# A change to a kernel

A Trainium2 kernel in raw Bass. Each change is traced through the code before it is run; then its result is given, and at the end why.

## The inputs

From the reference program:

~~~python
D_MODEL = 1024
BATCH = 1
SEQ = 512
DEPTH = 1
HEAD_DIM = 64
A_HEADS = 8
A_Q_RANK = 256
A_V_LATENT = 128
IDX_HEADS = 8
IDX_DIM = 64
B_HEADS = 8
D_FF = 2816
MAX_TOPK = 256
Q_BLOCK = 128
ROPE_THETA = 10000.0
EPS = 1e-6
A_WIDTH = A_HEADS * HEAD_DIM
B_WIDTH = B_HEADS * HEAD_DIM
IN_SPLITS = (A_Q_RANK, HEAD_DIM, A_V_LATENT, IDX_DIM, IDX_HEADS,
             B_WIDTH, B_WIDTH, B_WIDTH, D_MODEL, D_MODEL)
IN_COLS = sum(IN_SPLITS)
CHUNK = 64
D_MIX = D_MODEL
M_HEADS = 4
M_WIDTH = D_MIX // 2
M_HEAD_DIM = M_WIDTH // M_HEADS
CONV_WIDTH = 4
A_HEADS_2 = 4
A_WIDTH_2 = D_MIX - M_WIDTH
A_HEAD_DIM = A_WIDTH_2 // A_HEADS_2
A_QK_DIM = A_HEAD_DIM // 2
IN_SIZES = (2 * M_WIDTH, M_WIDTH, M_WIDTH, M_HEADS, M_HEADS, A_WIDTH_2, A_WIDTH_2, A_WIDTH_2)
IN_COLS_2 = sum(IN_SIZES)
IN_SPLITS_2 = tuple(int(s) for s in np.cumsum(IN_SIZES)[:-1])
N_GROUPS = 4
EXPERTS_PER_GROUP = 8
N_EXPERTS = N_GROUPS * EXPERTS_PER_GROUP
TOP_K = 2
D_EXPERT = D_MODEL // 2
def setup_inputs(seed=0):
    out = dict(first_inputs(seed))
    for name, value in second_inputs(seed + 1).items():
        if name != "x":
            out[name + "_2"] = value
    return out
def setup_inputs(seed=0):
    import zlib
    import numpy as np
    out = dict(_drawn_inputs(seed))
    spreads = {}
    factors = {'g_cq': 3.033,
     'g_q_a': 5.344,
     'g_k_a': 6.546,
     'g_ffn2': 3.176,
     'norm1_w_2': 2.833,
     'b_igate_2': 64.0,
     'conv_b_2': 37.592,
     'm_norm_w_2': 40.44,
     'q_norm_w_2': 5.538,
     'k_norm_w_2': 5.764,
     'lambda_k1_2': 64.0,
     'a_norm_w_2': 33.112,
     'b_group_2': 29.056,
     'b_expert_2': 39.336,
     'norm2_w_2': 8.0}
    for name, (base, spread) in spreads.items():
        noise = np.random.default_rng([zlib.crc32(name.encode()), seed]).standard_normal(out[name].shape)
        drawn = base * np.exp(spread * noise) if base else spread * noise
        out[name] = __import__('jax').numpy.asarray(drawn.astype(out[name].dtype))
    for name, factor in factors.items():
        out[name] = (out[name] * factor).astype(out[name].dtype)
    return out
~~~

## The kernel

This version passes the check below. Parts that the changes do not touch are left out, as marked.

~~~python
import collections
import contextlib
import functools
import itertools
import numpy as np
import concourse.bass as bass
from concourse import mybir
F32 = mybir.dt.float32
F32R = mybir.dt.float32r
I32 = mybir.dt.int32
ALU = mybir.AluOpType
ACT = mybir.ActivationFunctionType
# ... lines 13 to 17 left out
NSTAGE, NSPLIT, AHEAD = 5, 4, 2
NB = 32
BLK = 64
# ... lines 21 to 26 left out
    at = 0
# ... lines 28 to 64 left out
class Step:
    def __init__(self, kind, **what):
        self.kind = kind
        self.key = self.unit = self.bank = self.y = self.gain = None
        self.n = self.m = self.k = self.i = 0
        for name in what:
            object.__setattr__(self, name, what[name])
class Use:
    def __init__(self, t, before, at):
        self.t, self.before, self.at = t, before, at
# ... lines 75 to 77 left out
    def take(self, until):
        t, before, at = self.slots.popleft()
        self.slots.append([t, until, at])
        return Use(t, before, at)
class Banks:
    def __init__(self, tiles):
        self.t, self.until, self.turn = tiles, [None] * len(tiles), 0
    def take(self, until, n=None):
        if n is None:
            n = self.turn = (self.turn + 1) % len(self.t)
        before, self.until[n] = self.until[n], until
        return Use(self.t[n], before, n)
class Unit:
    pass
class Counts:
    OWN = {"w_hi": "weights_high", "w_lo": "weights_low"}
    def __init__(self, nc, ctx):
        self.nc, self.ctx = nc, ctx
        self.sems, self.n, self.at, self.real, self.engine = {}, {}, {}, False, None
# ... lines 97 to 100 left out
    def did(self, stream, *key, by=1):
        name = stream if by == 16 else self.OWN.get(stream, self.engine)
        n = self.n[name] = self.n.get(name, 0) + by
        if not self.real:
            assert (stream,) + key not in self.at, (stream, key)
            self.at[(stream,) + key] = name, n
        assert self.at[(stream,) + key] == (name, n)
        return self.sem(name), by
    def after(self, stream, *key):
        if not self.real:
            return None, 1
        name, n = self.at[(stream,) + key]
        return self.sem(name), n
class Nothing:
    def then_inc(self, sem, by):
        return self
# ... lines 117 to 119 left out
    def wait_ge(self, sem, value):
        if self.e is not None and self.passed.get(id(sem), 0) < value:
            self.passed[id(sem)] = value
            self.e.wait_ge(sem, value)
# ... lines 124 to 159 left out
def build(nc, A, out):
    with contextlib.ExitStack() as ctx:
        counts = Counts(nc, ctx)
        did, after = counts.did, counts.after
# ... lines 164 to 172 left out
        def pair(shape, name="t"):
            return sb(shape, F32R, name + "H"), sb(shape, F32R, name + "L")
        def twice(size, name):
            at = place[0]
            t = sb([128, size], F32, name)
            return t, nc.alloc_sbuf_tensor_at(name + "L", [128, size], F32R, offset=at)
        def ring(n, shape, name):
            return Ring([sb(shape, F32, name) for _ in range(n)])
        banks = Banks([ctx.enter_context(nc.psum_tensor(f"bank{i}", [128, 512], F32)) for i in range(8)])
# ... lines 182 to 213 left out
        def wcols(name, c0, n, k0=0, K=8):
            v = A[name].rearrange("(k p) n -> p k n", p=128)
            return v[:, k0:k0 + K, c0:c0 + n]
        stages, highs = Ring(stage), Ring(wH)
        units = []
        ahead = [AHEAD]
        def unit(parts, k, n, until, whole=False):
            u = Unit()
            u.i, u.parts, u.size, u.ahead, u.inner, u.whole = len(units), parts, k * n, ahead[0], False, whole
            assert u.size <= CAP
            u.raw = stages.take(until)
            if whole:
                u.F = u.raw.t[0][:, 0:u.size].rearrange("p (k n) -> p k n", k=k)
                units.append(u)
                return u
            u.high = highs.take(until)
            u.H = u.high.t[:, 0:u.size].rearrange("p (k n) -> p k n", k=k)
            u.L = u.raw.t[1][:, 0:u.size].rearrange("p (k n) -> p k n", k=k)
            units.append(u)
            return u
        def dense(steps, key, parts, K, act, until, ready=None, n=None):
            s = Step("dense", key=key, K=K, act=act, ready=ready)
            s.unit = unit([(0, parts)], K, 128, ("mm",) + key)
# ... lines 237 to 239 left out
        def rows(steps, name, part, n, act, until, kk, b4=None):
            s = Step("rows", key=(name,), n=n, act=act, k=kk)
            s.unit = unit([(0, part(kk))], 2, n, ("mm", name, kk))
# ... lines 243 to 253 left out
        class Chunk:
# ... lines 255 to 265 left out
            def turn(self, steps, n=None):
# ... lines 267 to 274 left out
        def ffn(gate, up, down, gain, nxt):
# ... lines 276 to 279 left out
            for half in range(2):
                for m in range(11):
# ... lines 282 to 285 left out
                    s.bg = dense(steps, ("gate",) + key, wcols(gate, c0, 128), 8, h, ("gate_r",) + key, "norm" if first else None)
# ... lines 287 to 290 left out
                    s.bu = dense(steps, ("up",) + key, wcols(up, c0, 128), 8, h, ("up_r",) + key)
# ... lines 292 to 300 left out
                for m in range(8):
                    key = (gain, half, m)
                    s = Step("down", key=key, gain=gain, i=half, m=m, hid=hid)
                    while len(chunks) < 11 * m + 11:
                        c, n = len(chunks), min(8, 88 - len(chunks))
                        parts = []
                        for m2 in range(c // 11, (c + n - 1) // 11 + 1):
                            k0, k1 = max(0, c - 11 * m2), min(11, c + n - 11 * m2)
                            parts.append(((11 * m2 + k0 - c) * 128, wcols(down, m2 * 128, 128, half * 11 + k0, k1 - k0)))
                        u = unit(parts, n, 128, ("mm", "down", gain, half, (c + n - 1) // 11))
# ... lines 311 to 317 left out
                    steps.append(Step("ahead", unit=s.chunks[10][0]))
# ... lines 319 to 324 left out
        def mixer1():
# ... lines 326 to 329 left out
            M.yb = yb = pair([128, 4, 512], "yb")
# ... lines 331 to 341 left out
            M.ya = ya = pair([128, 4, 512], "ya")
# ... lines 343 to 360 left out
            M.PT, pr, M.ol = pair([128, 4, 4, 128], "PT"), ring(4, [128, 512], "p"), pair([128, 512], "ol")
# ... lines 362 to 366 left out
            high = itertools.cycle((4, 5, 6, 7))
            filled, left = [0], []
            def gate(n=None):
                g = filled[0]
                filled[0] += 1
                b = dense(steps, ("gt", g), wcols("w_in", 2056 + 1024 * (g % 2) + (g // 2) * 128, 128), 8, h, ("gt", g), None, n)
                left.append(Step("gate", n=g, bank=b, gt=gts.take(("gst%d" % (g % 2), g))))
# ... lines 374 to 381 left out
            def score(i, half, where):
                for hd in range(4 * half, 4 * half + 4, 2):
                    add(Step("score", i=i, n=hd, banks=[banks.take(("srelu", i, hd + e), next(where)) for e in range(2)],
# ... lines 385 to 392 left out
            for m in range(2):
                bcq.append(dense(steps, ("cq", m), wcols("w_in", m * 128, 128), 8, h, ("cqf", m), "norm" if m == 0 else None, 4 + m))
# ... lines 395 to 403 left out
            zb, qi, qa, b3s, probs, P = {}, {}, {}, {}, {}, Unit()
            jobs = [(i, g, hh) for i in range(4) for g in range(2) for hh in range(4)]
            low4 = itertools.cycle((0, 1, 2, 3, 4, 5))
            def project(name, m):
                b = dense(steps, (name, m), wcols({"qi": "w_q_idx", "qa": "w_uq_a"}[name], m * 128, 128, 0, 2), 2, cq, ("cy", name, m), ("cqn", 1), next(high))
# ... lines 409 to 412 left out
            def qk(c, which, n):
                b = dense(steps, ("qk", c, which), wcols("w_in", (520, 1032)[which] + c * 128, 128), 8, h, ("qkf", c, which), None, n)
                left.append(Step("split_qk", n=c, k=which, bank=b, y=gts.take(("qk", c, which)), held=("mm", "b1", 2 * c - 1) if c else ("sc", 3, 7)))
            def vb_rows(kk):
                ROWS["vb"] = rows(steps, "vb", lambda k2: wcols("w_in", 1544, 512, 2 * k2, 2), 512, h, "vb", kk, ROWS.get("vb"))
            def vw_rows(kk):
                ROWS["vw"] = rows(steps, "vw", lambda k2: wcols("w_vw", 0, 136, 2 * k2, 2), 136, h, "va", kk, ROWS.get("vw"))
            def project_ki():
                P.ki = rope_chunk("ki", None, dense(steps, ("ki",), wcols("w_k2", 128, 128), 8, h, ("cy", "ki"), None, 7), times="g_mix")
            def project_ka():
                P.ka = rope_chunk("ka", None, dense(steps, ("ka",), wcols("w_k2", 0, 128), 8, h, ("cy", "ka"), None, 7), "blk64", "g_k_a", times="g_mix")
            def cq_norm():
                s = Step("cq_norm", sq=cn.sq, bank=banks.take(("cqln",), 5))
                s.rr, s.y = tiles[1].take(("cqy", 1)), [tiles[2].take(("cqn", k)) for k in range(2)]
                add(s)
            def b1(hd):
                zb[hd] = [banks.take(("bexp", hd, j), 3 * (hd % 2) + j) for j in range(3)]
                add(Step("b1", n=hd, z=zb[hd]))
            def part(kind, hd):
                add(Step(kind, n=hd, z=zb[hd]))
            def b3(hd):
                b3s[hd] = banks.take(("yb", hd), 3 * (hd % 2))
                add(Step("b3", n=hd, bank=b3s[hd]))
            def b3_split(hd):
                add(Step("b3_split", n=hd, bank=b3s[hd]))
# ... lines 438 to 454 stand in the diff
            P.ki.copy(steps)
            cq_norm()
            vw_rows(1)
            vw_rows(2)
            vw_rows(3)
            P.ki.turn(steps, 6)
            add(Step("split_va", banks=ROWS["vw"]))
            project("qi", 0)
            qi[0].copy(steps)
            project_ka()
            vb_rows(0)
            project("qi", 1)
            P.ka.copy(steps)
            P.ka.norm(steps, next(high))
            qi[1].copy(steps)
            project("qi", 2)
            qi[0].turn(steps, next(high))
            project("qi", 3)
            add(Step("split_wuv"))
            P.ka.turn(steps, next(high))
# ... lines 475 to 477 left out
            qi[1].turn(steps, next(high))
            project("qa", 0)
            qi[2].turn(steps, next(high))
            vb_rows(2)
            qa[0].copy(steps)
            qi[3].turn(steps, next(high))
            project("qa", 1)
            qa[1].copy(steps)
            qa[0].norm(steps, next(high))
            vb_rows(3)
            score(1, 0, high)
            qa[0].turn(steps, next(high))
# ... lines 490 to 492 left out
            qa[1].norm(steps, next(high))
            project("qa", 2)
            qa[2].copy(steps)
            qa[1].turn(steps, next(high))
            score(2, 0, high)
            qa[2].norm(steps, next(high))
# ... lines 499 to 501 left out
            qa[2].turn(steps, next(high))
            score(3, 0, low4)
            qa[3].norm(steps, next(low4))
            qk(0, 0, 6)
            topk(1)
            qa[3].turn(steps, next(low4))
# ... lines 508 to 512 left out
            gate(5)
# ... lines 514 to 520 left out
            gate(6)
            gate(7)
# ... lines 523 to 547 left out
            gate(6)
# ... lines 549 to 554 left out
            gate(7)
# ... lines 556 to 581 left out
            gate(6)
            part("b1_split", 4)
            gate(7)
# ... lines 585 to 607 left out
            gate(6)
# ... lines 609 to 615 left out
            gate(7)
# ... lines 617 to 625 left out
            gate(6)
# ... lines 627 to 631 left out
            gate(7)
            b3_split(6)
            part("b2_exp", 7)
            evict()
            topk(1)
            part("b2_split", 7)
            part("b2", 7)
            gate(6)
            evict()
            topk(2)
            b3(7)
            topk(2)
            gate()
            b3_split(7)
            evict()
# ... lines 647 to 672 stand in the diff
            expand(1)
            logits(7)
            values(2)
            turn_p(6)
            logits(8)
            turn_p(7)
            logits(9)
            expand(2)
            values(3)
            logits(10)
            turn_p(8)
            turn_p(9)
            expand(3)
            logits(11)
            logits(12)
            turn_p(10)
            values(4)
            turn_p(11)
            logits(13)
            logits(14)
            turn_p(12)
            expand(4)
            values(5)
            turn_p(13)
            logits(15)
            turn_p(14)
            values(6)
            turn_p(15)
# ... lines 701 to 707 stand in the diff
                loaded[n] = s.sg
                add(s)
# ... lines 710 to 717 stand in the diff
                    load_gate(2 * m + 4)
                    load_gate(2 * m + 5)
                add(Step("split_mg", m=m, mt=s.mt))
            for m in range(8):
                b = dense(steps, ("wo", m), wcols("w_out", m * 128, 128), 8, mg, ("x", "mix1", m))
                if m == 0:
                    first = steps.pop()
                    continue
                if m == 1:
                    second = steps.pop()
                    add(Step("dense_pair", pair=(first, second)))
                    add(Step("add_x", key=("mix1", 0), bank=first.bank, m=0, by=None, ready=("mm", "wo", 0)))
                    operand(steps, "g_ffn2", 0, ("x", "mix1", 0))
                add(Step("add_x", key=("mix1", m), bank=b, m=m, by=None, ready=("mm", "wo", m)))
                operand(steps, "g_ffn2", m, ("x", "mix1", m))
            return steps, M
        def mixer2():
# ... lines 735 to 759 left out
            def conv(m, n):
                convs[m] = dense(steps, ("conv", m), wcols("w_in_2", m * 128, 128), 8, h, ("craw", m), None, n)
# ... lines 762 to 769 left out
            def out_gate(hd, n):
                b = dense(steps, ("so", hd), wcols("w_in_2", 1536 + hd * 128, 128), 8, h, ("sor", hd), None, n)
# ... lines 772 to 778 left out
            def rows_of(name, c0, kk, b4):
                rows(steps, name, lambda k2: wcols("w_in_2", c0, 512, 2 * k2, 2), 512, h, name, kk, b4)
            proj, chunks = {}, {}
            def project(hd, which, n=None):
                proj[hd, which] = dense(steps, ("aqk", hd, which), wcols("w_in_2", (2056, 2568)[which] + hd * 128, 128), 8, h, ("cy", "aqk", hd, which), None, n)
# ... lines 784 to 815 left out
            P = Unit()
            P.mv = P.av = None
            def project_if():
                P.b_if = dense(steps, ("if",), wcols("w_if", 0, 128), 8, h, ("fr", 0), "norm", 4)
# ... lines 820 to 930 left out
            chunks[0, 0].turn(steps)
# ... lines 932 to 935 left out
            chunks[0, 1].turn(steps)
# ... lines 937 to 949 left out
            probs, outs = {}, [0]
            def add_out(m, half, src, ready):
                b = dense(steps, ("w2o", half, m), wcols("w_out_2", m * 128, 128, 4 * half, 4), 4, src, ("x", ("mixh", "mix2")[half], m), ready)
                left.append(Step("add_x", key=(("mixh", "mix2")[half], m), bank=b, m=m, by=None, ready=("mm", "w2o", half, m)))
            def fill():
                add_out(outs[0], 0, hm, ("hm", 3))
                outs[0] += 1
            def turn(n):
                add(Step("turn_a", n=n, bank=banks.take(("dpt", n)), p=probs[n]))
            def values(hd):
# ... lines 960 to 966 left out
            def logits(n):
# ... lines 968 to 970 left out
                probs[n] = s.p0
# ... lines 972 to 977 left out
            chunks[1, 0].turn(steps)
# ... lines 979 to 982 left out
            turn(0)
            chunks[1, 1].turn(steps)
            turn(1)
# ... lines 986 to 991 left out
            turn(2)
            turn(3)
# ... lines 994 to 997 left out
            chunks[2, 0].turn(steps)
            chunks[2, 1].norm(steps)
            logits(6)
            chunks[2, 1].turn(steps)
            values(0)
            logits(7)
            turn(4)
            turn(5)
# ... lines 1006 to 1011 left out
            turn(6)
            turn(7)
# ... lines 1014 to 1018 left out
            chunks[3, 0].turn(steps)
            chunks[3, 1].norm(steps)
            turn(8)
            chunks[3, 1].turn(steps)
            values(1)
            logits(11)
            turn(9)
            logits(12)
            fill()
            turn(10)
            evict()
            logits(13)
            turn(11)
            fill()
            logits(14)
            turn(12)
            evict()
            values(2)
            logits(15)
            turn(13)
            finish(1)
            turn(14)
            fill()
            turn(15)
# ... lines 1043 to 1045 left out
            values(3)
# ... lines 1047 to 1049 left out
            for m in range(8):
                if m == 2:
                    for n in reversed(range(NMOE + NLOW)):
                        t = [nc.alloc_sbuf_tensor_at(f"stage_moe{n}{part}", [128, 1024], dt, offset=moe_low + 4096 * n) for part, dt in (("", F32), ("L", F32R))]
# ... lines 1054 to 1060 left out
            assert outs[0] == 8
            return steps, M
        NGR = 3
        def moe():
# ... lines 1065 to 1092 left out
            b = dense(steps, ("router",), wcols("w_r", 0, 128), 8, h, ("lgT",), "norm")
# ... lines 1094 to 1130 left out
            def weights(src, k, n, until):
                u = Unit()
                u.i, u.parts, u.size, u.ahead, u.inner, u.whole = len(units), [(0, src)], k * n, ahead[0], False, True
# ... lines 1134 to 1234 left out
        def pe_program(pe):
            def mm3(o, a, b, start, stop, skip=False):
                pe.matmul(o, a[0], b[0], start=start, stop=False, skip_group_check=skip)
                pe.matmul(o, a[0], b[1], start=False, stop=False, skip_group_check=skip)
                return pe.matmul(o, a[1], b[0], start=False, stop=stop, skip_group_check=skip)
# ... lines 1240 to 1246 left out
            def free(use):
                if use.before:
                    pe.wait_ge(*after(*use.before))
            def dense(s):
                u, o = s.unit, s.bank.t
                pe.wait_ge(*after("w_lo", u.i))
# ... lines 1253 to 1255 left out
                for k in range(s.K):
# ... lines 1257 to 1260 left out
                    t = mm3(o[:, :], (u.H[:, k, :], u.L[:, k, :]), (s.act[0][:, k, :], s.act[1][:, k, :]), k == 0, k == s.K - 1)
                t.then_inc(*did("mm", *s.key))
            def dense_pair(s):
                for d, k0, k1 in ((0, 0, 7), (1, 0, 7), (0, 7, 8), (1, 7, 8)):
                    g = s.pair[d]
                    if k0 == 0:
                        pe.wait_ge(*after("w_lo", g.unit.i))
                        free(g.bank)
                    for k in range(k0, k1):
                        pe.wait_ge(*after("mg", k))
                        t = mm3(g.bank.t[:, :], (g.unit.H[:, k, :], g.unit.L[:, k, :]), (g.act[0][:, k, :], g.act[1][:, k, :]), k == 0, k == g.K - 1)
                    if k1 == 8:
                        t.then_inc(*did("mm", *g.key))
            def down(s):
                free(s.bank)
                for k, (u, j) in enumerate(s.chunks):
                    pe.wait_ge(*after("w_lo", u.i))
                    if s.m == 0:
                        pe.wait_ge(*after("hid", s.gain, s.i, k))
                    t = mm3(s.bank.t[:, :], (u.H[:, j, :], u.L[:, j, :]), (s.hid[0][:, k, :], s.hid[1][:, k, :]), k == 0, k == 10)
# ... lines 1281 to 1292 left out
            def rows(s):
                u = s.unit
                pe.wait_ge(*after("w_lo", u.i))
                for tt in range(4):
                    if s.k == 0:
                        free(s.banks[tt])
                    for j in range(2):
                        k = 2 * s.k + j
                        t = mm3(s.banks[tt].t[:, 0:s.n], (s.act[0][:, k, tt * 128:(tt + 1) * 128], s.act[1][:, k, tt * 128:(tt + 1) * 128]),
                                (u.H[:, j, :], u.L[:, j, :]), k == 0, k == 7)
# ... lines 1303 to 1312 left out
            def ffn_stage(steps):
                for s in steps:
# ... lines 1315 to 1318 left out
                    elif s.kind == "dense":
                        dense(s)
# ... lines 1321 to 1325 left out
            def mixer1_stage(steps, M):
                for s in steps:
# ... lines 1328 to 1332 left out
                    elif s.kind == "dense":
                        dense(s)
                    elif s.kind == "dense_pair":
                        dense_pair(s)
                    elif s.kind == "rows":
                        rows(s)
# ... lines 1339 to 1366 left out
                    elif s.kind == "turn_p":
                        for e in range(2):
# ... lines 1369 to 1372 left out
                            t.then_inc(*did("mm", "turn_p", n + e))
                    elif s.kind == "values":
                        pe.wait_ge(*after("pt", 4 * n + 3))
                        free(s.bank)
                        for q in range(i + 1):
                            t = mm3(s.bank.t[:, :], both(M.va, slice(None), q, slice(None)), both(M.PT, slice(None), q, slice(None), slice(None)), q == 0, q == i)
                        t.then_inc(*did("mm", "values", n))
                    elif s.kind == "expand":
                        pe.wait_ge(*after("ol", n))
                        for c2 in range(2):
                            free(s.banks[c2])
                            mm3(s.banks[c2].t[:, 0:256], both(M.wuv, slice(None), 2 * s.g + c2, slice(None)),
                                both(M.ol, slice(None), slice(256 * c2, 256 * c2 + 256)), True, True).then_inc(*did("mm", "expand", n, c2))
                    elif s.kind == "b1":
                        c, po = n // 2, slice(64 * (n % 2), 64 * (n % 2) + 64)
                        pe.wait_ge(*after("qk", c, 1))
                        for j in range(4):
# ... lines 1390 to 1392 left out
                            mm3(z.t[:, off:off + N], both(M.kb, po, slice(128 * j, 128 * j + 128)), both(M.qb, po, slice(128 * j, 512)),
# ... lines 1394 to 1400 left out
                            for j2 in range(j, 4):
                                o2, N = REG[j2][2], 512 - 128 * j2
                                at = off + 128 * (j2 - j)
                                for part in M.SP[n % 2]:
                                    t = pe.matmul(s.z[bk].t[:, at:at + N], rmats[:, 0, :] if j2 == j else rmats[:, 1, :], part[:, o2:o2 + N],
                                                  start=False, stop=True, skip_group_check=True)
                        t.then_inc(*did("mm", "b2", n))
                    elif s.kind == "b3":
                        c = n // 2
                        pe.wait_ge(*after("vb", 3))
                        pe.wait_ge(*after("weights_b", n))
                        free(s.bank)
                        for j in range(4):
                            o, N = REG[j][2], 512 - 128 * j
# ... lines 1415 to 1429 stand in the diff
                        t.then_inc(*did("mm", "ob", m))
            def mixer2_stage(steps, M):
                for s in steps:
                    n = s.n
                    if s.kind == "norm":
                        norm(s)
                    elif s.kind == "columns":
                        columns(s)
                    elif s.kind == "dense":
                        dense(s)
                    elif s.kind == "rows":
                        rows(s)
                    elif s.kind == "chunk_norm":
                        chunk_norm(s.c)
                    elif s.kind == "chunk_turn":
# ... lines 1445 to 1469 left out
                    elif s.kind == "head_scores":
                        k = n % 2
                        pe.wait_ge(*after("conv", 4 + n))
                        for j in range(4):
# ... lines 1474 to 1476 left out
                            t = mm3(s.zs[bk].t[:, off:off + N], both(M.mk[k], slice(None), slice(128 * j, 128 * j + 128)),
                                    both(M.mq[k], slice(None), slice(128 * j, 512)), True, True, skip=True)
                        t.then_inc(*did("mm", "mz", n))
                    elif s.kind == "head_values":
# ... lines 1481 to 1489 left out
                        for j in range(4):
                            o, N = REG[j][2], 512 - 128 * j
                            t = mm3(s.bn.t[:, 128 * j:512], both(M.mv, slice(None), j, slice(n * 128, n * 128 + 128)), both(M.S, slice(None), slice(o, o + N)),
# ... lines 1493 to 1519 left out
                    elif s.kind == "dvalues":
# ... lines 1521 to 1523 left out
                        for j in range(4):
                            t = mm3(s.bank.t[:, 128 * j:512], both(M.mv, slice(None), j, slice(n * 128, n * 128 + 128)),
# ... lines 1526 to 1531 left out
            def expert_steps(steps):
                for s in steps:
                    n = s.n
                    if s.kind == "turn_x":
                        pe.wait_ge(*after("xg%d" % s.xg.at, n))
                        free(s.bank)
                        rows = s.xg.t[0:BLK, :].rearrange("s (c p k) -> s c p k", c=2, k=4)
                        for k in range(8):
                            t = pe.transpose(s.bank.t[:, k * BLK:(k + 1) * BLK], rows[:, k // 4, :, k % 4], mat("ident")[0:BLK, 0:BLK])
# ... lines 1541 to 1584 left out
            def moe_stage(steps, M):
                for s in steps:
                    n, q = s.n, s.k
                    if s.kind == "dense":
                        dense(s)
# ... lines 1590 to 1662 left out
        def act_program(act):
            state = {"table": None, "unit": 0}
# ... lines 1665 to 1668 left out
            def free(use):
                if use.before:
                    act.wait_ge(*after(*use.before))
# ... lines 1672 to 1675 left out
            def weights_to(n):
                while state["unit"] <= min(n, M3.main - 1):
                    if not units[state["unit"]].whole:
                        round_weights(units[state["unit"]])
                    state["unit"] += 1
            def weights_for(u):
                if u.inner:
                    if not u.whole:
                        round_weights(u)
                else:
                    weights_to(u.i + u.ahead)
# ... lines 1687 to 1695 left out
            def operand(s):
                act.wait_ge(*after(*s.ready))
                act.activation(h[0][:, s.k, :], xT[:, s.k, :], ACT.Copy, scale=col(s.gain, s.k)).then_inc(*did("hh", s.gain, s.k))
# ... lines 1699 to 1739 left out
            def ffn_stage(steps):
                for s in steps:
# ... lines 1742 to 1749 left out
                    elif s.kind == "down":
                        weights_to(s.chunks[10][0].i)
                    elif s.kind == "ahead":
                        weights_for(s.unit)
                    elif s.kind == "dense":
                        weights_for(s.unit)
# ... lines 1756 to 1765 left out
                        act.activation(sn[:, :], ang[:, :], ACT.Sin).then_inc(*did("sin"))
                        act.activation(cs[:, :], ang[:, :], ACT.Sin, scale=0.5).then_inc(*did("half_sin"))
                    elif s.kind == "operand":
                        operand(s)
                    elif s.kind == "square":
                        square(s)
                    elif s.kind == "barrier":
                        for e in s.events:
                            act.wait_ge(*after(*e))
            def mixer1_stage(steps, M):
                for s in steps:
                    n, i, m = s.n, s.i, s.m
                    if s.kind == "norm":
                        norm(s)
# ... lines 1780 to 1786 stand in the diff
                    elif s.kind == "chunk_norm":
                        chunk_norm(s.c)
                    elif s.kind == "chunk_turn":
                        chunk_turn(s.c)
                    elif s.kind == "operand":
                        operand(s)
                    elif s.kind == "square":
                        square(s)
                    elif s.kind == "split_rows":
                        split_rows(s)
                    elif s.kind == "cq_square":
                        for k in range(2):
                            act.wait_ge(*after("cqf", k))
                            free(s.sq[k])
                            act.activation(s.sq[k].t[:, :], M.cqf[:, k, :], ACT.Square).then_inc(*did("cqsq", k))
# ... lines 1802 to 1824 left out
                    elif s.kind == "logits":
                        W = 128 * (i + 1)
                        for e in range(2):
# ... lines 1828 to 1830 left out
                            act.activation(s.p[e].t[:, 0:W], s.banks[e].t[:, 0:W], ACT.Exp, bias=M.st[:, n + e, 0:1], accum_out=M.st[:, n + e, 1:2]).then_inc(*did("pexp", n + e))
                    elif s.kind == "turn_p":
                        for e in range(2):
                            act.wait_ge(*after("mm", "turn_p", n + e))
                            if n >= 4:
                                act.wait_ge(*after("mm", "values", n // 4 - 1))
                            src = s.banks[e].t[:, 0:128 * (i + 1)].rearrange("p (s n) -> p s n", n=128)
                            act.activation(M.PT[0][:, 0:i + 1, s.k + e, :], src, ACT.Copy).then_inc(*did("pth", n + e))
                    elif s.kind == "values":
                        act.wait_ge(*after("mm", "values", n))
                        if n:
                            act.wait_ge(*after("mm", "expand", n - 1, 1))
                        act.activation(M.ol[0][:, :], s.bank.t[:, :], ACT.Copy).then_inc(*did("olh", n))
                    elif s.kind == "expand":
                        for c2 in range(2):
                            act.wait_ge(*after("mm", "expand", n, c2))
                            for e2 in range(2):
                                pp = slice(64 * e2, 64 * e2 + 64)
                                act.activation(M.ya[0][pp, 2 * s.g + c2, i * 128:(i + 1) * 128], s.banks[c2].t[pp, 128 * e2:128 * e2 + 128],
                                               ACT.Copy).then_inc(*did("yah", n, c2, e2))
# ... lines 1851 to 1866 left out
                        act.activation(x[:, :], x[:, :], ACT.Ln, bias=col("one")).then_inc(*did("bln", n))
                    elif s.kind == "b1_split":
                        act.wait_ge(*after("bsp", n, 2))
                        act.activation(M.SPH[n % 2][:, :], M.T[n % 2][0][:, :], ACT.Copy).then_inc(*did("sph", n))
                    elif s.kind == "b2_exp":
                        act.wait_ge(*after("mm", "b2", n))
                        act.wait_ge(*after("sp", n))
                        table("log_exp")
                        for j, o, N in PARTS:
                            act.activation(M.T[n % 2][0][:, o:o + N], s.z[j].t[:, 0:N], ACT.Exp).then_inc(*did("bexp", n, j))
                    elif s.kind == "b2_split":
                        act.wait_ge(*after("bexp", n, 2))
                        act.activation(M.SPH[n % 2][:, :], M.T[n % 2][0][:, :], ACT.Copy).then_inc(*did("weights_bh", n))
                    elif s.kind == "b3_split":
                        c, pp = n // 2, slice(64 * (n % 2), 64 * (n % 2) + 64)
# ... lines 1882 to 1888 stand in the diff
                        act.wait_ge(*after("sg%d" % s.s2.at, 2 * m + 1))
                        act.activation(s.s2.t[:, :], s.s2.t[:, :], ACT.Sigmoid).then_inc(*did("sgb", m))
                    elif s.kind == "split_mg":
                        if m == 0:
                            act.wait_ge(*after("gst0", 14))
                            act.wait_ge(*after("gst1", 15))
                        act.wait_ge(*after("gsum", m))
                        act.activation(M.mg[0][:, m, :], s.mt.t[:, :], ACT.Copy).then_inc(*did("mgh", m))
            def mixer2_stage(steps, M):
                for s in steps:
                    n, m = s.n, s.m
                    if s.kind == "norm":
                        norm(s)
                    elif s.kind == "dense":
                        weights_for(s.unit)
                    elif s.kind == "rows":
                        weights_for(s.unit)
# ... lines 1906 to 2107 left out
            for k in range(8):
                operand(Step("operand", gain="g_ffn1", k=k, ready=("x_in%d" % (k // 2),)))
                if k == 0:
                    weights_to(0)
            weights_to(AHEAD - 1)
# ... lines 2113 to 2119 left out
        def dve_program(dve):
            state = {"unit": 0, "rt": 1}
            def free(use):
                if use.before:
                    dve.wait_ge(*after(*use.before))
            def remainder(u):
                dve.wait_ge(*after("w_hi", u.i))
                dve.tensor_tensor(u.raw.t[1][:, 0:u.size], u.raw.t[0][:, 0:u.size], u.high.t[:, 0:u.size].bitcast(F32), ALU.subtract).then_inc(*did("w_lo", u.i))
            def weights_to(n):
                while state["unit"] <= min(n, M3.main - 1):
                    if not units[state["unit"]].whole:
                        remainder(units[state["unit"]])
                    state["unit"] += 1
            def weights_for(u):
                if u.inner:
                    if not u.whole:
                        remainder(u)
                else:
                    weights_to(u.i + u.ahead)
            def low(L, src, H, scale=1.0):
                if scale == 1.0:
                    return dve.tensor_tensor(L, src, H.bitcast(F32), ALU.subtract)
                return dve.scalar_tensor_tensor(L, src, scale, H.bitcast(F32), ALU.mult, ALU.subtract)
# ... lines 2143 to 2145 left out
            def operand(s):
                dve.wait_ge(*after("hh", s.gain, s.k))
# ... lines 2148 to 2190 left out
            def rope_tables():
# ... lines 2192 to 2202 left out
                c2 = float(np.float32(np.round((2 * np.pi - c1) * 2 ** 21) / 2 ** 21))
                c3 = float(2 * np.pi - c1 - c2)
                for j, c in enumerate((c1, c2, c3)):
# ... lines 2206 to 2215 left out
            def ffn_stage(steps):
                for s in steps:
# ... lines 2218 to 2220 left out
                    elif s.kind == "down":
                        weights_to(s.chunks[10][0].i)
                    elif s.kind == "ahead":
                        weights_for(s.unit)
                    elif s.kind == "dense":
                        weights_for(s.unit)
                    elif s.kind == "gate_r":
                        dve.wait_ge(*after("mm", "gate", *key))
# ... lines 2229 to 2242 left out
                    elif s.kind == "add_x":
                        add_x(s)
                    elif s.kind == "operand":
                        operand(s)
                    elif s.kind == "square":
                        square(s)
                    elif s.kind == "barrier":
                        for e in s.events:
                            dve.wait_ge(*after(*e))
            def mixer1_stage(steps, M):
                for s in steps:
                    n, i, m = s.n, s.i, s.m
                    if s.kind == "columns":
                        columns(s)
# ... lines 2257 to 2263 stand in the diff
                    elif s.kind == "chunk_norm":
                        chunk_norm(s.c)
                    elif s.kind == "chunk_turn":
                        chunk_turn(s.c)
                    elif s.kind == "add_x":
                        add_x(s)
                    elif s.kind == "operand":
                        operand(s)
                    elif s.kind == "square":
                        square(s)
                    elif s.kind == "split_rows":
                        split_rows(s)
                    elif s.kind == "cqf":
                        dve.wait_ge(*after("mm", "cq", m))
# ... lines 2278 to 2318 left out
                    elif s.kind == "logits":
# ... lines 2320 to 2323 left out
                        for e in range(2):
                            dve.wait_ge(*after("pexp", n + e))
# ... lines 2326 to 2328 left out
                    elif s.kind == "turn_p":
                        for e in range(2):
                            src = s.banks[e].t[:, 0:128 * (i + 1)].rearrange("p (s n) -> p s n", n=128)
                            dve.wait_ge(*after("pth", n + e))
                            low(M.PT[1][:, 0:i + 1, s.k + e, :], src, M.PT[0][:, 0:i + 1, s.k + e, :]).then_inc(*did("pt", n + e))
                    elif s.kind == "values":
                        dve.wait_ge(*after("olh", n))
                        low(M.ol[1][:, :], s.bank.t[:, :], M.ol[0][:, :]).then_inc(*did("ol", n))
                    elif s.kind == "expand":
                        for c2 in range(2):
                            for e2 in range(2):
                                pp, at = slice(64 * e2, 64 * e2 + 64), slice(i * 128, (i + 1) * 128)
                                dve.wait_ge(*after("yah", n, c2, e2))
                                low(M.ya[1][pp, 2 * s.g + c2, at], s.banks[c2].t[pp, 128 * e2:128 * e2 + 128], M.ya[0][pp, 2 * s.g + c2, at]).then_inc(*did("ya", n, c2, e2))
                    elif s.kind == "gate":
# ... lines 2344 to 2352 left out
                        low(t[1][:, :], s.y.t[:, :], t[0][:, :], (0.125, 1.0)[s.k]).then_inc(*did("qk", n, s.k))
                    elif s.kind == "b1_max":
                        x = M.T[n % 2][0]
                        dve.wait_ge(*after("bln", n))
                        for j, o, N in PARTS:
                            dve.scalar_tensor_tensor(x[:, o:o + N], s.z[j].t[:, 0:N], 0.0, x[:, o:o + N], ALU.max, ALU.add).then_inc(*did("bsp", n, j))
                    elif s.kind == "b1_split":
                        dve.wait_ge(*after("sph", n))
                        low(M.T[n % 2][1][:, :], M.T[n % 2][0][:, :], M.SPH[n % 2][:, :]).then_inc(*did("sp", n))
                    elif s.kind == "b2_split":
                        dve.wait_ge(*after("weights_bh", n))
                        low(M.T[n % 2][1][:, :], M.T[n % 2][0][:, :], M.SPH[n % 2][:, :]).then_inc(*did("weights_b", n))
                    elif s.kind == "b3_split":
                        c, pp = n // 2, slice(64 * (n % 2), 64 * (n % 2) + 64)
                        dve.wait_ge(*after("ybh", n))
# ... lines 2368 to 2374 stand in the diff
                        dve.tensor_tensor(y[:, :], s.s1.t[:, :], s.ba.t[:, :], ALU.mult).then_inc(*did("ga", m))
                        dve.wait_ge(*after("sgb", m))
                        dve.wait_ge(*after("mm", "ob", m))
                        dve.tensor_tensor(s.s2.t[:, :], s.s2.t[:, :], s.bb.t[:, :], ALU.mult).then_inc(*did("gb", m))
                        dve.wait_ge(*after("ga", m))
                        dve.wait_ge(*after("gb", m))
                        dve.tensor_tensor(y[:, :], y[:, :], s.s2.t[:, :], ALU.add).then_inc(*did("gsum", m))
                    elif s.kind == "split_mg":
                        dve.wait_ge(*after("mgh", m))
                        low(M.mg[1][:, m, :], s.mt.t[:, :], M.mg[0][:, m, :]).then_inc(*did("mg", m))
            def mixer2_stage(steps, M):
                for s in steps:
                    n, m = s.n, s.m
                    if s.kind == "columns":
                        columns(s)
                    elif s.kind == "dense":
                        weights_for(s.unit)
                    elif s.kind == "rows":
                        weights_for(s.unit)
# ... lines 2394 to 2549 left out
            def choose(s, M):
# ... lines 2551 to 2595 left out
                K = NB + NX
# ... lines 2597 to 2676 left out
                            dve.tensor_tensor(xt[:, tt, 512 * c:512 * c + 512], s.banks[i].t[:, :], xt[:, tt, 512 * c:512 * c + 512], ALU.add).then_inc(*did("add", n, i))
# ... lines 2678 to 2710 left out
            for k in range(8):
                operand(Step("operand", gain="g_ffn1", k=k))
                if k == 0:
                    weights_to(0)
            weights_to(AHEAD - 1)
# ... lines 2716 to 2722 left out
        def pool_program(pool):
# ... lines 2724 to 2736 left out
            def mixer1_stage(steps, M):
                for s in steps:
# ... lines 2739 to 2746 left out
                    elif s.kind == "gate":
# ... lines 2748 to 2893 left out
def _layout(inputs):
# ... lines 2895 to 2919 left out
    for k in ("w1_gate", "w1_up", "w1_down", "w2_gate", "w2_up", "w2_down", "w_in", "w_o_a", "w_o_b", "w_out", "w_uq_a",
# ... lines 2921 to 2940 left out
~~~

## The check

Each version is built for the chip and then run in the instruction-level simulator with its race detector on. The run must end, and the outputs must be finite and agree with the reference within bounds. A version can fail by a data race, a semaphore race, a deadlock, NaN or inf, wrong values, a read of memory that it has not written, or a refusal by the build. The simulator fills memory that was never written with NaN and refuses most reads of bytes that still belong to an earlier tile. The race detector takes semaphore waits and drains, with what follows from them, as order. Queue order serves between TensorE's matmuls and transposes, except in the row-tile case below; on another engine it does not order a compute instruction's write after an earlier compute instruction's read, whatever the distance. It also counts as data races, when nothing orders them, two engines on one PSUM bank and 32-partition quadrant, reads included; two matmuls from different row tiles of one tiling mode into one bank and quadrant; and two Pool instructions in which different Q7 cores both read or both write the same 16 partitions, the cores being counted from each operand's start partition. A wait on an engine's compute instruction covers its earlier compute instructions. Most reads of SBUF or PSUM bytes last written under another tensor's name are refused, padding included.

## Change 1, to the kernel above

~~~diff
--- before.py
+++ after.py
@@ -438,17 +438,25 @@
             def logits(p):
                 s = Step("logits", n=2 * p, i=jobs[2 * p][0])
                 s.heads = [4 * g + hh for _, g, hh in jobs[2 * p:2 * p + 2]]
-                s.banks = [banks.take(("pexp", n)) for n in (2 * p, 2 * p + 1)]
+                s.banks = [banks.take(("pexp", n), next(six)) for n in (2 * p, 2 * p + 1)]
                 s.p = probs[p] = [pr.take(("mm", "turn_p", n)) for n in (2 * p, 2 * p + 1)]
                 add(s)
             def turn_p(p):
                 i, _, hh = jobs[2 * p]
-                add(Step("turn_p", n=2 * p, i=i, k=hh, banks=[banks.take(("pt", n)) for n in (2 * p, 2 * p + 1)], p=probs[p]))
+                add(Step("turn_p", n=2 * p, i=i, k=hh, banks=[banks.take(("pt", n), next(six)) for n in (2 * p, 2 * p + 1)], p=probs[p]))
             def values(grp):
-                add(Step("values", n=grp, i=jobs[4 * grp][0], bank=banks.take(("ol", grp))))
+                add(Step("values", n=grp, i=jobs[4 * grp][0], bank=banks.take(("ol", grp), next(six))))
             def expand(grp):
                 i, g, _ = jobs[4 * grp]
-                add(Step("expand", n=grp, i=i, g=g, banks=[banks.take(("ya", grp, c2, 1)) for c2 in range(2)]))
+                add(Step("expand", n=grp, i=i, g=g, banks=[banks.take(("ya", grp, c2, 1), next(six)) for c2 in range(2)]))
+            six, outs = itertools.cycle(range(6)), {}
+            def out_weights(m):
+                return unit([(0, wcols("w_o_a", m * 128, 128, 0, 4)), (512, wcols("w_o_b", m * 128, 128, 0, 4))], 8, 128, ("mm", "ob" if m >= 4 else "oa", m))
+            def out_b(m, n):
+                s = Step("out_b", m=m, unit=out_weights(m), bank=banks.take(("gb", m), n))
+                outs[m] = s.unit, s.bank
+                s.unit.ahead = min(AHEAD, 3 - m)
+                add(s)
             vw_rows(0)
             project_ki()
             factor_columns(steps, "g_mix", 4)
@@ -647,26 +655,28 @@
             logits(0)
             logits(1)
             topk(1)
-            gate()
+            gate(next(six))
             turn_p(0)
             logits(2)
-            gate()
+            gate(next(six))
             evict()
             topk(1)
             turn_p(1)
             topk(2)
             logits(3)
-            gate()
+            gate(next(six))
             turn_p(2)
             logits(4)
             evict()
             values(0)
             topk(2)
+            out_b(0, 6)
             expand(0)
             topk(1)
             turn_p(3)
             logits(5)
             turn_p(4)
+            out_b(1, 7)
             values(1)
             logits(6)
             turn_p(5)
@@ -701,7 +711,9 @@
             expand(5)
             expand(6)
             values(7)
+            out_b(2, next(six))
             expand(7)
+            out_b(3, next(six))
             loaded = {}
             def load_gate(n):
                 s = Step("load_gate", n=n, sg=sg.take(("ga", n // 2) if n % 2 == 0 else ("gsum", n // 2)))
@@ -710,8 +722,14 @@
             for n in range(4):
                 load_gate(n)
             for m in range(8):
-                s = Step("merge", m=m, u=unit([(0, wcols("w_o_a", m * 128, 128, 0, 4)), (512, wcols("w_o_b", m * 128, 128, 0, 4))], 8, 128, ("mm", "ob", m)))
-                s.ba, s.bb = banks.take(("ga", m)), banks.take(("gb", m))
+                s = Step("merge", m=m)
+                if m in outs:
+                    s.u, s.bb = outs[m]
+                    s.ba = banks.take(("ga", m), next(b for b in six if b not in (outs[2][1].at, outs[3][1].at)))
+                    banks.turn = 5
+                else:
+                    s.u = out_weights(m)
+                    s.ba, s.bb = banks.take(("ga", m)), banks.take(("gb", m))
                 s.s1, s.s2, s.mt = loaded[2 * m], loaded[2 * m + 1], mt.take(("mg", m))
                 add(s)
                 if m < 6:
@@ -1415,15 +1433,23 @@
                             t = mm3(s.bank.t[:, 128 * j:512], both(M.vb, slice(None), j, slice(c * 128, (c + 1) * 128)),
                                     both(M.SP[n % 2], slice(None), slice(o, o + N)), j == 0, j == 3)
                         t.then_inc(*did("mm", "b3", n))
+                    elif s.kind == "out_b":
+                        pe.wait_ge(*after("w_lo", s.unit.i))
+                        pe.wait_ge(*after("yb", 7))
+                        free(s.bank)
+                        for k in range(4):
+                            t = mm3(s.bank.t[:, :], (s.unit.H[:, 4 + k, :], s.unit.L[:, 4 + k, :]), (M.yb[0][:, k, :], M.yb[1][:, k, :]), k == 0, k == 3)
+                        t.then_inc(*did("mm", "ob", m))
                     elif s.kind == "merge":
                         pe.wait_ge(*after("w_lo", s.u.i))
                         if m == 0:
                             pe.wait_ge(*after("ya", 7, 1, 1))
-                            pe.wait_ge(*after("yb", 7))
                         free(s.ba)
                         for k in range(4):
                             t = mm3(s.ba.t[:, :], (s.u.H[:, k, :], s.u.L[:, k, :]), (M.ya[0][:, k, :], M.ya[1][:, k, :]), k == 0, k == 3)
                         t.then_inc(*did("mm", "oa", m))
+                        if m < 4:
+                            continue
                         free(s.bb)
                         for k in range(4):
                             t = mm3(s.bb.t[:, :], (s.u.H[:, 4 + k, :], s.u.L[:, 4 + k, :]), (M.yb[0][:, k, :], M.yb[1][:, k, :]), k == 0, k == 3)
@@ -1780,7 +1806,7 @@
                     elif s.kind == "dense_pair":
                         for g in s.pair:
                             weights_for(g.unit)
-                    elif s.kind in ("dense", "rows"):
+                    elif s.kind in ("dense", "rows", "out_b"):
                         weights_for(s.unit)
                     elif s.kind == "chunk_copy":
                         chunk_copy(s.c)
@@ -1882,7 +1908,7 @@
                         act.wait_ge(*after("mm", "b3", n))
                         act.activation(M.yb[0][pp, c, :], s.bank.t[pp, :], ACT.Copy).then_inc(*did("ybh", n))
                     elif s.kind == "merge":
-                        weights_for(s.u)
+                        weights_to(s.u.i + (3 if m < 4 else AHEAD))
                         table("sigmoid")
                         act.wait_ge(*after("sg%d" % s.s1.at, 2 * m))
                         act.activation(s.s1.t[:, :], s.s1.t[:, :], ACT.Sigmoid).then_inc(*did("sga", m))
@@ -2257,7 +2283,7 @@
                     elif s.kind == "dense_pair":
                         for g in s.pair:
                             weights_for(g.unit)
-                    elif s.kind in ("dense", "rows"):
+                    elif s.kind in ("dense", "rows", "out_b"):
                         weights_for(s.unit)
                     elif s.kind == "chunk_copy":
                         chunk_copy(s.c)
@@ -2368,7 +2394,7 @@
                         low(M.yb[1][pp, c, :], s.bank.t[pp, :], M.yb[0][pp, c, :]).then_inc(*did("yb", n))
                     elif s.kind == "merge":
                         y = s.mt.t
-                        weights_for(s.u)
+                        weights_to(s.u.i + (3 if m < 4 else AHEAD))
                         dve.wait_ge(*after("sga", m))
                         dve.wait_ge(*after("mm", "oa", m))
                         free(s.mt)
~~~

### Trace

1. Hunks in order.
 - Builder: `logits`, `turn_p`, `values`, `expand` take explicit banks from `six` (0..5). New `out_weights` and `out_b` are added; unit use ends at `oa` for m<4.
 - Order: three `gate(next(six))`, `out_b(0, 6)`, `out_b(1, 7)`, then `out_b(2)` and `out_b(3)` around `expand(7)`.
 - Merge builder: m<4 reuses the stored unit and bank, `ba` is from `six`, and `banks.turn = 5`.
 - PE: an `out_b` branch is added. Merge loses its `yb` wait and skips the B half for m<4.
 - ACT and DVE: `out_b` calls `weights_for`; merge calls `weights_to(s.u.i + (3 if m < 4 else AHEAD))`.

2. Bank sequence from the first call. logits(0) 0,1; logits(1) 2,3; gate 4; turn_p(0) 5,0; logits(2) 1,2; gate 3; evict; turn_p(1) 4,5; logits(3) 0,1; gate 2; turn_p(2) 3,4; logits(4) 5,0; evict; values(0) 1; expand(0) 2,3. Could a take wait on an eviction that comes later in step order? Bank 4 (first gate) is next taken by turn_p(1), after the first evict. Bank 3 is next taken by turn_p(2). Bank 2 is next taken by expand(0), after the second evict. The body of `evict` is left out; two gates before one evict fit it emptying `left`. No forward wait is visible.

3. Middle trip. turn_p(3) 4,5; logits(5) 0,1; turn_p(4) 2,3; values(1) 4; logits(6) 5,0; turn_p(5) 1,2; expand(1) 3,4; logits(7) 5,0; values(2) 1; turn_p(6) 2,3. Each bank's previous holder is an earlier step: values(2) on bank 1 waits for `pt` 10 of turn_p(5), a wait its own operand also implies. Later, logits(11) 3,4 waits for turn_p(8), and logits(12) 5,0 for turn_p(9). Both precede.

4. Last trip. expand(4) 0,1; values(5) 2; turn_p(13) 3,4; logits(15) 5,0; turn_p(14) 1,2; values(6) 3; turn_p(15) 4,5; expand(5) 0,1; expand(6) 2,3; values(7) 4; out_b(2) 5; expand(7) 0,1; out_b(3) 2. out_b(2) waits for `pt` 31 and out_b(3) for `ya` (6,0,1). These are events of earlier steps.

5. Merge banks. The held pair is 5 and 2. m=0 takes `ba` 3 (before: `ya` 6,1,1), m=1 takes 4 (`ol` 7), m=2 skips 5 and takes 0, m=3 takes 1. `bb` is 6,7,5,2. With turn 5, m=4 takes 6,7 (before `gb` 0, `gb` 1); m=5 takes 0,1 (`ga` 2, 3); m=6 takes 2,3 (`gb` 3, `ga` 0); m=7 takes 4,5 (`ga` 1, `gb` 2). No bank is double booked, and for merges 4 to 7 every event comes from a merge at least two steps earlier. `wo` then takes 6,7,0..5 behind merges 4 to 7.

6. Does a rotating take between `out_b(0)` and merge 0 land on held bank 6 or 7? Every printed helper that takes a bank there now passes `six`, or bank 7 in `out_b(1, 7)`. The body of `topk` is left out and one `topk(1)` falls in that window; nothing printed shows it taking a bank.

7. Are banks 6 and 7 free at `out_b`? Their last printed holders are gates whose evictions precede `logits(0)`, and `free(s.bank)` waits on them.

8. Unit lifetime. out_b(m) reads `H[:, 4 + k]`, and merge m later reads `H[:, k]` on the same queue. The `until` for m<4 is ("mm","oa",m), the last reader. For m>=4 it is `ob`, issued after `oa`. Per the Trainium skill's TensorE page, MATMULs start and complete in program order, so releasing on the later one is sound.

9. Can the held units deadlock the rounding rings? Call the units u0..u7. The constants `NSTAGE, NSPLIT, AHEAD = 5, 4, 2` suggest five raw slots and four high slots, though the allocation is left out. The last gate g precedes u0. out_b(0), ahead 2, reaches u2, whose high slot was g-1's. out_b(1) reaches u3, whose slot was g's. out_b(2), ahead 1, and out_b(3), ahead 0, also stop at u3. No u4 is requested while u0 is held with PE still at `out_b`, so `min(AHEAD, 3 - m)` closes that cycle.

10. In merges: m=0 asks for u3 (done). m=1 asks for u4, high slot of u0, waiting for `oa` 0. PE reaches `oa` 0 with `w_lo` u0, `ya` 7 and bank 3 only. m=2 asks for u5: high slot needs `oa` 1, raw slot needs `oa` 0. m=3 asks for u6: `oa` 2 and `oa` 1. m=4 asks again for u6; m=5 for u7 (`oa` 3, `oa` 2). m=6 asks for wo 0, needing `ob` 4 and `oa` 3. PE's `ob` 4 needs `gb` 1 from DVE's merge 1, already passed. All are backward waits. The weight-load queue is left out; loads for u5..u7 need only `oa` events, which need no gate reload.

11. Removed wait. Merge's `after("yb", 7)` now stands in `out_b`, first run before merge 0 on PE. Event `yb` 7 is DVE's, after DVE waited for `ybh`, so both halves of `M.yb` are covered, heads 0 to 6 by DVE's earlier instructions. b3_split(7) precedes `logits(0)`, so the data exist and no cycle arises.

12. Counting. For m<4, `did("mm","ob",m)` occurs once, in `out_b`; `continue` skips the second. DVE waits `oa` then `ob`; the lower count is already met and still true. ACT and DVE both know the new kind, so each unit gets `w_hi` and `w_lo`.

13. Do row-tile conflicts arise from new bank neighbours? Each reuse goes through a reader's semaphore which itself followed the previous matmuls. `free` is printed for values, expand, out_b and merge; in logits and turn_p it lies in left-out lines, where takes already carried a `before`.

14. Operands. out_b is a bank-wide 512-column product over four 128-row slices, the same form as merge's B half, started at k=0 and stopped at k=3. Nothing else enters banks 6, 7, 5, 2 before `gb`, so the waiting sums survive. The values match the old ones.

15. After the stage, `banks.turn` is 5, possibly another phase than before. mixer2 mixes explicit and rotating takes in left-out lines, so a bad meeting there cannot be ruled out; none is printed.

16. Weighing: bank order, unit rings, the moved `yb` wait and event counts all close. The riskiest new access is the long hold of u0..u3 and four banks, closed by `s.unit.ahead = min(AHEAD, 3 - m)` and the filter on `six`. A remaining deadlock could come only from unseen takes. The forecast is a pass.

Verdict before the run: it passes the check (chance of passing: 80 in 100).

### Result

The version passed the check. It also gave the right result on a Trainium2 chip.

## Why change 1 passed

A near version deadlocked:

~~~text
DeadlockException: Deadlock detected!
simulate(): machine quiescent with 43 timeline(s) still parked — deadlock:
  core 0 I-12556: parked on SemWait { wait: SyncWait { sync_type: semaphore, id: 131, ant_name: Some("vector_done"), wait_mode: sem_ge_imm, wait_value: Some(593), wait_reg: None }, receive_overhead_ns: 8 }
  core 0 I-15398: parked on SemWait { wait: SyncWait { sync_type: semaphore, id: 112, ant_name: Some("matmul_done"), wait_mode: sem_ge_imm, wait_value: Some(239), wait_reg: None }, receive_overhead_ns: 7 }
[cut]
~~~

From that version to this one:

~~~diff
--- before.py
+++ after.py
@@ -726,5 +726,6 @@
                 if m in outs:
                     s.u, s.bb = outs[m]
-                    s.ba = banks.take(("ga", m), next(six))
+                    s.ba = banks.take(("ga", m), next(b for b in six if b not in (outs[2][1].at, outs[3][1].at)))
+                    banks.turn = 5
                 else:
                     s.u = out_weights(m)
~~~

The easiest place to break is the choice of `ba` in merges 0 to 3, while the early B products still hold banks 6, 7, 5 and 2. The deciding rule comes from the code: `take` records the bank's previous holder, and `free(s.ba)` makes the TensorE wait for that holder's event. `out_b(2)` takes bank 5 until `("gb", 2)`, and `expand(7)` takes 0 and 1. `out_b(3)` then takes 2, so the next values of `six` are 3, 4, 5.

The near version used plain `next(six)`. Merge 2 therefore got bank 5 for `ba`, the same bank as its own `s.bb`. The TensorE waits there for `gb` 2 before it issues `oa` 2. The VectorE waits for `mm oa 2` before it can do `ga` 2 and `gb` 2. Neither can move. The parked wait on `matmul_done` 239 is likely the VectorE's for `mm oa 2`; the message names neither the engines nor the steps.

The filter `b not in (outs[2][1].at, outs[3][1].at)` skips 5, so `ba` is 3, 4, 0, 1. `banks.turn = 5` then starts merge 4 on 6 and 7, whose events are `gb` 0 and `gb` 1. Merges 5 to 7 likewise wait only on earlier merges. A version with the filter but without that assignment was not run.

The trace in hindsight. The forecast was right. Step 5 decided it: it found the skip of bank 5 and showed that every event that merges 4 to 7 wait for belongs to an earlier merge. Step 16 names "the filter on `six`" as a closing line, though no step spelled out the cycle that an unfiltered merge 2 would form. Steps 2, 6, 7, 13 and 15 leaned on the left-out bodies of `evict` and `topk`, earlier bank holders, the `free` calls of logits and turn_p, and mixer2; step 9 took the ring sizes from the constants. The pass settles these doubts for the simulator's check, and the chip run separately gave the right result.

To carry over. When a result is computed early and keeps its PSUM bank, list the banks still held at each later take from the same rotation. Check that none is released only by an event which itself needs the matmul about to be issued.
